# A change to a kernel

A Trainium2 kernel in raw Bass. Each change is traced through the code before it is run; then its result is given, and at the end why.

## The inputs

From the reference program:

~~~python
D_MODEL = 1024
BATCH = 1
SEQ = 512
DEPTH = 2
DEC_BATCH = 8
DEC_SEQ = 1
PAST_LEN = 2048
PAGE_SIZE = 128
N_META = 16
N_MIXERS = 2
N_ATTN_LAYERS = (DEPTH + 1) // 2
N_SSD_LAYERS = DEPTH // 2
N_HEADS = 16
HEAD_DIM = D_MODEL // N_HEADS
N_KV_HEADS = 4
N_IDX_HEADS = 8
IDX_DIM = 64
TOPK_MAX = 256
Q_BLOCK = 128
Q_DIM = N_HEADS * HEAD_DIM
KV_DIM = N_KV_HEADS * HEAD_DIM
QI_DIM = N_IDX_HEADS * IDX_DIM
ATTN_IN_DIM = Q_DIM + 2 * KV_DIM + QI_DIM + IDX_DIM + N_IDX_HEADS
D_INNER = 2 * D_MODEL
SSD_HEAD_DIM = 64
SSD_HEADS = D_INNER // SSD_HEAD_DIM
SSD_GROUPS = 4
HEADS_PER_GROUP = SSD_HEADS // SSD_GROUPS
D_STATE = 128
CONV_W = 4
CONV_DIM = D_INNER + 2 * SSD_GROUPS * D_STATE
SSD_IN_DIM = D_INNER + CONV_DIM + SSD_HEADS
CHUNK = 128
FFN_HIDDEN = 2816
EPS = 1e-6
kernel_name = 'dsa_ssd_macaron_meta_hybrid_step'
~~~

The reference program's inputs, by name, type and shape:

~~~text
x_prompt: float32 [1, 512, 1024]
x_sample: float32 [8, 1, 1024]
cache_k: float32 [1, 161, 128, 4, 64]
cache_v: float32 [1, 161, 128, 4, 64]
cache_kidx: float32 [1, 161, 128, 64]
page_table: int32 [8, 16]
state_ssm: float32 [1, 8, 32, 64, 128]
state_conv: float32 [1, 8, 3, 3072]
meta_tokens: float32 [16, 1024]
norm_ffn_a: float32 [2, 1024]
w_ffn_a_in: float32 [2, 1024, 5632]
w_ffn_a_out: float32 [2, 2816, 1024]
norm_mix: float32 [2, 1024]
norm_ffn_b: float32 [2, 1024]
w_ffn_b_in: float32 [2, 1024, 5632]
w_ffn_b_out: float32 [2, 2816, 1024]
w_attn_in: float32 [1, 1024, 2120]
q_norm: float32 [1, 64]
k_norm: float32 [1, 64]
kidx_norm: float32 [1, 64]
w_attn_out: float32 [1, 1024, 1024]
w_ssd_in: float32 [1, 1024, 5152]
conv_w: float32 [1, 4, 3072]
conv_b: float32 [1, 3072]
dt_bias: float32 [1, 32]
a_log: float32 [1, 32]
d_skip: float32 [1, 32]
gate_norm: float32 [1, 2048]
w_ssd_out: float32 [1, 2048, 1024]
~~~

## The kernel

This version passes the check below. Parts that the changes do not touch are left out, as marked.

~~~python
from contextlib import ExitStack
import numpy as np
import concourse.bass as bass
from concourse import mybir
F32 = mybir.dt.float32
F32R = mybir.dt.float32r
BF16 = mybir.dt.bfloat16
I32 = mybir.dt.int32
U32 = mybir.dt.uint32
ALU = mybir.AluOpType
ACT = mybir.ActivationFunctionType
AX = mybir.AxisListType
# ... lines 13 to 16 left out
META, SEQ, S = 16, 512, 8
# ... lines 18 to 39 left out
BIG = 1e30
GONE = -3e38
# ... lines 42 to 46 left out
def _section(name, count):
    SECTIONS.append((name, sum(c for _, _, c in SECTIONS), count))
# ... lines 49 to 60 left out
BASE = {name: base for name, base, _ in SECTIONS}
COUNT = {name: count for name, _, count in SECTIONS}
# ... lines 63 to 65 left out
class Chain:
# ... lines 67 to 76 left out
    def after(self, n):
        self.eng.wait_ge(self.sem, n)
# ... lines 79 to 85 left out
def build(nc, I, O, upto=99):
# ... lines 87 to 116 left out
    dve_chain, pool_chain, act_chain = sem("dve_chain"), sem("pool_chain"), sem("act_chain")
# ... lines 118 to 126 left out
    bias = sb("bias", [P, 4, T], F32, core_ctx)
# ... lines 128 to 214 left out
    def chunks(eng, count, body, chain=None, per=0):
# ... lines 216 to 231 left out
        def load(i, u, wait=True):
# ... lines 233 to 370 left out
    def dve_normed_out(dve, chain, section, dst, k, count, first=0, tiles=2):
# ... lines 372 to 399 left out
    def pool_sumsq(pool, chain, k, section, tiles=1):
# ... lines 401 to 450 left out
        base = BASE[section] + first
        lo = META if section == "ssd_in" and first == 13 else kept_from(section)
        def body(i, u, norm=None):
            n, slot = base + u, (base + u) % 2
            pe.wait_ge(epilogue_done, i + (n + 1))
            pe.wait_ge(wl_ready, i + (n + 1))
            for kt in range(DT):
                if norm is not None and kt == (NORM_AT if norm else NORM_AT + 1):
                    pe_norm(pe, norm)
                ready(kt)
                for t in range(tiles):
                    c = (kt * 2 + t) * P
                    for w, x in ((wh, xh), (wh, xl), (wl, xh)):
                        for h in range(2):
                            mm = nc.tensor.matmul(acc[:, slot * 4 + 2 * t + h, 0:(N - lo) // 2], w[:, slot, c:c + P],
                                                  x[:, kt, half_of(lo, h)],
                                                  start=(kt == 0 and w is wh and x is xh),
                                                  stop=(kt == DT - 1 and w is wl))
            mm.then_inc(chunk_done, 1)
        count = COUNT[section] if count is None else count
        if norm is None:
            chunks(pe, count, body)
            return
        body(0, 0, norm)
        pe.wait_ge(std_ready, norm + 1)
        body(0, 1)
        with pe.Fori(1, count // 2) as i:
            for u in range(2):
                body(i * 2, u)
    def pe_singles(pe, section, kts, rh, rl, ready):
        base, lo = BASE[section], kept_from(section)
        def body(i, u):
            n, slot = base + u, (base + u) % 2
            pe.wait_ge(epilogue_done, i + (n + 1))
            pe.wait_ge(wl_ready, i + (n + 1))
            for kt in range(kts):
                ready(kt)
                for w, xlow in ((wh, False), (wh, True), (wl, False)):
                    for h in range(2):
                        x = (rl if xlow else rh)(kt)[:, half_of(lo, h)]
                        mm = nc.tensor.matmul(acc[:, slot * 4 + h, 0:(N - lo) // 2], w[:, slot, kt * P:(kt + 1) * P], x,
                                              start=(kt == 0 and w is wh and not xlow),
                                              stop=(kt == kts - 1 and w is wl))
            mm.then_inc(chunk_done, 1)
        chunks(pe, COUNT[section], body)
    def pe_ffn(pe, f, k):
        for g, kts in enumerate(GROUPS):
            pe_pairs(pe, f"in{f}{g}", lambda kt: pe.wait_ge(xl_ready, DT * k + kt + 1), norm=None if g else k)
            pe_singles(pe, f"out{f}{g}", kts, lambda kt: gh[:, kt], lambda kt: gl[:, kt],
                       lambda kt: pe.wait_ge(g_ready, GBASE[f, g] + kt + 1 + CREDIT))
    def ffn_norm_k(f):
        return NORM[f"ffn{f}"]
    kic_loaded, att_in_done = sem("kic_loaded"), sem("att_in_done")
    sp_keys_loaded = [sem("sp_keys_loaded0"), sem("sp_keys_loaded1")]
    pool_loaded = [sem("pool_loaded0"), sem("pool_loaded1")]
    kv_used = sem("kv_used")
    rows_ready = sem("rows_ready")
    consts = sem("consts")
    headsq, headsum, headstd = sem("headsq"), sem("headsum"), sem("headstd")
    turned, turned_copied = sem("turned"), sem("turned_copied")
    dots_done, relu_done, wsum_done = sem("dots_done"), sem("relu_done"), sem("wsum_done")
    sdots_done, sdots_read = sem("sdots_done"), sem("sdots_read")
    count_asked, count_done = sem("count_asked"), sem("count_done")
    sscore_done, sscore_copied = sem("sscore_done"), sem("sscore_copied")
    sside = sem("sside")
    sraw_done, sraw_ready = sem("sraw_done"), sem("sraw_ready")
    qk_done, neg_ready, exp_done = sem("qk_done"), sem("neg_ready"), sem("exp_done")
    pt_done, pt_ready, pv_done = sem("pt_done"), sem("pt_ready"), sem("pv_done")
    mqk_done, mneg_ready, msub_ready, mexp_done = sem("mqk_done"), sem("mneg_ready"), sem("msub_ready"), sem("mexp_done")
    mt_done, mpt_ready, o_done, o_copied = sem("mt_done"), sem("mpt_ready"), sem("o_done"), sem("o_copied")
    rinv_ready, rt_done, rt_ready, r_done, r_used = (sem("rinv_ready"), sem("rt_done"), sem("rt_ready"), sem("r_done"),
                                                     sem("r_used"))
    first_asked, first_done, first_ready = sem("first_asked"), sem("first_done"), sem("first_ready")
    vpad_ready, spart_done, spart_ready = sem("vpad_ready"), sem("spart_done"), sem("spart_ready")
    spv_done, so_ready = sem("spv_done"), sem("so_ready")
    at_xh, at_xl = sem("at_xh"), sem("at_xl")
    sexp_asked, sexp_done = sem("sexp_asked"), sem("sexp_done")
    dve_side = sem("dve_side")
    headrinv, headspread, headread = sem("headrinv"), sem("headspread"), sem("headread")
    spread_ready = sem("spread_ready")
# ... lines 531 to 537 stand in the diff
    SKEYS = NPG + 1
    def wide(ap, w):
        return ap[:, 0:2, 0:w // 2] if w > 512 else ap[:, 0:1, 0:w]
    def flat(ap, w):
        return ap[:, 0:w].rearrange("p (a n) -> p a n", a=2 if w > 512 else 1)
    def half_rows(b):
        return slice(b * HD, (b + 1) * HD)
    def page_of(eng, s, g):
        return eng.value_load(pages[0:1, ds(s * NPG + g, 1)], min_val=0, max_val=POOL - 1)
    def sp_index_pages(sp, g):
        for s in range(S):
            pg = page_of(sp, s, g)
            half = (s % 2) * HD
            dst = kic[half:half + HD, s // 2, ds(g, 1), :].rearrange("p a c -> p (a c)")
            src = I["kidx"][ds(pg, 1)].rearrange("a p c -> p (a c)")
            sp.dma_start(dst, src).then_inc(kic_loaded, 16)
    def sp_keys(sp):
        with sp.Fori(0, S // 2) as i:
            for q in range(2):
                for g in range(NPG // 2):
                    pg = page_of(sp, i * 2 + q, g)
                    if g == 0:
                        sp.wait_ge(kv_used, i * 2 + (q + 1))
                    sp.dma_start(kv[:, q, g * 256:(g + 1) * 256],
                                 I["kpages"][ds(pg, 1)].rearrange("a p c -> p (a c)")).then_inc(sp_keys_loaded[q], 16)
    def pool_keys_values(pool):
        pool.wait_ge(rows_ready, 2)
        krows = I["kpages"].rearrange("a p c -> (a p) c")
        vrows = I["vpages"].rearrange("a (q r) c -> (a q) (r c)", q=8)
        for s in range(S):
            pool.wait_ge(kv_used, s + 1)
            for g in range(NPG // 2, NPG):
                n = s * NPG + g
                nc.gpsimd.indirect_dma_start(kv[:, s % 2, g * 256:(g + 1) * 256], None, krows,
                                             bass.IndirectOffsetOnAxis(krow[:, n:n + 1], 0)).then_inc(pool_loaded[s % 2], 16)
        for s in range(S):
            pool.wait_ge(kv_used, S + s + 1)
            nc.gpsimd.indirect_dma_start(kv[:, s % 2], None, vrows,
                                         bass.IndirectOffsetOnAxis(vrow[:, s:s + 1], 0)).then_inc(pool_loaded[s % 2], 16)
    def pe_attention(pe):
        pe.wait_ge(epilogue_done, BASE["attn_out"] + CREDIT)
        for s in range(S):
            for t in range(VT2):
                c = s * 256 + t * P
                mm = nc.tensor.matmul(acc[0:1, c // 512, c % 512:c % 512 + P], hT[:, V0 + t, T + s:T + s + 1], ident[:],
                                      start=True, stop=True)
        mm.then_inc(turned, 1)
        for c, first, m in VBLOCKS:
            for t in range(VT2):
                nc.tensor.transpose(acc[0:m, 4 + c // 2, (c % 2) * 256 + t * P:(c % 2) * 256 + (t + 1) * P],
                                    hT[:, V0 + t, first:first + m], ident[:])
            first, m = (first, m) if c < 4 else (T, S)
            nc.tensor.transpose(acc[0:m, 7, c * NIH:(c + 1) * NIH],
                                hT[HD:HD + NIH, KI0, first:first + m],
                                ident[HD:HD + NIH, HD:HD + NIH])
        mm = nc.tensor.matmul(acc[:, 7, 64:96], swap[:], hT[:, QI0:QI0 + QIT, T:N], start=True, stop=True)
        mm.then_inc(turned, 1)
        pe.wait_ge(turned_copied, 1)
        for n, t in enumerate(NORMED):
            pe.wait_ge(headsq, n + 1)
            w = pick[:, PICK - 2 * n:PICK - 2 * n + HROWS]
            for h in range(2):
                mm = nc.tensor.matmul(acc[0:HROWS, h, 0:H], w, scr[:, n % 4, h * H:(h + 1) * H],
                                      start=(n == 0), stop=(n == len(NORMED) - 1))
            mm.then_inc(headsum, 1)
        pe.wait_ge(turned_copied, 5)
        mm = nc.tensor.matmul(acc[:, 7, 128:192], ones[0:S, :], wsel[:].rearrange("p s h -> p (s h)"), start=True, stop=True)
        mm.then_inc(turned, 1)
        kicf = kic[:].rearrange("p s g c -> p s (g c)")
        def cached_dots(s0):
            for g in range(NPG):
                for s in (s0, s0 + 1):
                    half = (s % 2) * HD
                    c = (s // 2) * P + g * NIH
                    mm = nc.tensor.matmul(acc[:, 4 + s % 2, c:c + NIH], kicf[half:half + HD, s // 2, g::NPG],
                                          qis[half:half + HD, s, :], start=True, stop=True)
            mm.then_inc(sdots_done, 2)
        pe.wait_ge(kic_loaded, 16 * S * NPG)
        cached_dots(0)
        for i, n in enumerate(SPREADS):
# ... lines 618 to 640 left out
        for j, q0, w in QTILES:
# ... lines 642 to 726 left out
        def meta_qk(k):
            j, a = PACKS[k]
            q0 = QTILES[j - 1][1]
# ... lines 730 to 740 left out
        def qk(n):
            j, a, r = PAIRS[n]
            q0, w = QTILES[j - 1][1], P * j
# ... lines 744 to 768 left out
        def meta_turn(k):
            pe.wait_ge(mexp_done, k + 1)
            if k + 1 < len(PACKS):
# ... lines 772 to 775 left out
        def meta_pv(k):
            a = PACKS[k][1]
# ... lines 778 to 839 left out
    def act_attention(act):
# ... lines 841 to 848 left out
        for j, q0, w in QTILES:
# ... lines 850 to 890 left out
        def out_copy(k):
            j, a = PACKS[k]
            q0 = QTILES[j - 1][1]
# ... lines 894 to 920 left out
        act.wait_ge(r_used, len(PACKS))
        for t in range(QT):
            nc.scalar.activation(xh[:, t], hT[:, t], ACT.Copy).then_inc(at_xh, 1)
    def dve_attention(dve, chain):
# ... lines 925 to 983 left out
        for j, q0, w in QTILES:
# ... lines 985 to 1008 left out
        for e in range(2):
            dots = acc[0:1, 6 + e, e * 256:e * 256 + 32].rearrange("p (s h) -> p s h", h=NIH)
            chain.link(nc.vector.scalar_tensor_tensor(
                own.rearrange("p (s e h) -> p s e h", e=2, h=NIH)[:, :, e], dots, 0.0,
                wib[0:1].rearrange("p (s e) h -> p s e h", e=2)[:, :, e], ALU.max, ALU.mult))
        chain.link(nc.vector.tensor_reduce(scs[0:1, :, NPG], own.rearrange("p (s h) -> p s h", s=S), AX.X, ALU.add))
        chain.link(nc.vector.tensor_scalar(scs[:], scs[:], 0.0, None, ALU.add))
        bits = scs[:].bitcast(I32)
        chain.link(nc.vector.tensor_scalar(kmask[:], bits, 31, -2 ** 31, ALU.arith_shift_right, ALU.bitwise_or))
        chain.link(nc.vector.tensor_tensor(keys[:], bits, kmask[:], ALU.bitwise_xor))
        ukeys, umask = keys[:].bitcast(U32), kmask[:].bitcast(U32)
        chain.link(nc.vector.tensor_scalar(umask, ukeys, 16, None, ALU.logical_shift_right))
        chain.link(nc.vector.tensor_copy(khi[:], umask))
        chain.link(nc.vector.tensor_scalar(umask, ukeys, 0xFFFF, None, ALU.bitwise_and))
        nc.vector.tensor_copy(klo[:], umask).then_inc(sdots_read, 1)
        dve.wait_ge(sdots_read, 1)
        chain.link(nc.vector.memset(cand[:], 2.0 ** 15))
        dve.wait_ge(first_asked, 1)
        nc.vector.tensor_copy(mask0[:], acc[:, 3, 0:META]).then_inc(dve_side, 1)
        groups = acc[:, 3, 256:512].rearrange("p (a b d) -> p a b d", a=2, b=2)
        inb = in_block[:].rearrange("p (r b) -> p r b", b=2)
        for a in range(2):
            ins = nc.vector.tensor_tensor(vpad[a], groups[:, a].unsqueeze(1).broadcast_to([P, REP, 2, HD]),
                                          inb.unsqueeze(3).broadcast_to([P, REP, 2, HD]), ALU.mult)
            ins.then_inc(vpad_ready if a else dve_side, 1)
        dve.wait_ge(vpad_ready, 1)
        s0 = acc[:, 2, 0:2 * META].rearrange("p (a m) -> p a m", a=2)
        chain.link(nc.vector.scalar_tensor_tensor(neg0[:], s0, -QSCALE, mask0[:].unsqueeze(1).broadcast_to([P, 2, META]),
                                                  ALU.mult, ALU.subtract))
        chain.link(nc.vector.tensor_reduce(min0[:], neg0[:], AX.X, ALU.min))
        nc.vector.tensor_tensor(neg0[:], neg0[:], min0[:].unsqueeze(2).broadcast_to([P, 2, META]), ALU.subtract
                                ).then_inc(first_ready, 1)
        hit = prod.rearrange("p s g h -> p (s g h)")[:, 0:S * SKEYS].rearrange("p (s g) -> p s g", s=S)
        def over_groups(ap):
            return ap.unsqueeze(2).broadcast_to([P, S, SKEYS])
        taken = chosen = None
        for j, q0, w in QTILES:
            row = bias[:, j - 1, 0:w]
            def largest():
                if taken:
                    chain.after(taken)
                return chain.mark(nc.vector.max(top8[:], row))
            def take_away(found):
                chain.after(found)
                return chain.mark(nc.vector.match_replace(row, top8[:], row, GONE))
            for r in range(0, TOPK_P // 8, 2):
                n = ((j - 1) * (TOPK_P // 8) + r) // 2
                b = 15 - n % 16
                found = largest()
                if n == 1:
                    dve.wait_ge(first_done, 1)
                    chain.link(nc.vector.tensor_reduce(sum0[:], neg0[:], AX.X, ALU.add))
                    chain.link(nc.vector.reciprocal(sum0[:], sum0[:]))
                    nc.vector.tensor_tensor(neg0[:], neg0[:], sum0[:].unsqueeze(2).broadcast_to([P, 2, META]), ALU.mult
                                            ).then_inc(first_ready, 2)
                if chosen:
                    chain.after(chosen)
                hits = chain.mark(nc.vector.tensor_tensor(hit, khi[:], over_groups(cand[:]), ALU.is_ge))
                taken = take_away(found)
                chain.after(hits)
                with nc.allow_low_precision(reason="counts up to 17 are exact in bfloat16"):
                    nc.vector.tensor_reduce(cnt_b[:], hit, AX.X, ALU.add).then_inc(count_asked, 1)
                found = largest()
                dve.wait_ge(count_done, n + 1)
                stepped = chain.mark(nc.vector.tensor_scalar(step[:], acc[:, 7, 0:S], TOPK_S - 0.5, 2.0 ** b,
                                                             ALU.is_ge, ALU.mult))
                taken = take_away(found)
                chain.after(stepped)
                chosen = chain.mark(nc.vector.scalar_tensor_tensor(
                    cand[:], step[:], -(2.0 ** (b - 1)) if b else -1.0, cand[:], ALU.add, ALU.add))
                if n == 15:
                    chain.after(chosen)
                    chain.link(nc.vector.tensor_tensor(hit, khi[:], over_groups(cand[:]), ALU.subtract))
                    chain.link(nc.vector.tensor_scalar(hit, hit, -1.0, 1.0, ALU.max, ALU.min))
                    nc.vector.scalar_tensor_tensor(khi[:], hit, 65536.0, klo[:], ALU.mult, ALU.add).then_inc(dve_side, 1)
                    chosen = chain.mark(nc.vector.memset(cand[:], 2.0 ** 15))
            chain.after(taken)
            picked = chain.mark(nc.vector.tensor_scalar(row, row, GONE / 1.5, -BIG, ALU.is_gt, ALU.mult))
            if j == 1:
                chain.after(picked)
                diag = bias[:, 0, q0:w]
                nc.vector.tensor_tensor(diag, diag, negm[:], ALU.add).then_inc(dve_side, 1)
            taken = None
        chain.after(chosen)
        smax3 = smax[:].rearrange("p (s h) -> p s h", s=S)
        gt = klo
        def sample_threshold():
            chain.link(nc.vector.tensor_tensor(gt[:], khi[:], over_groups(cand[:]), ALU.is_gt))
            with nc.allow_low_precision(reason="counts up to 17 are exact in bfloat16"):
                nc.vector.tensor_reduce(cnt_b[:], gt[:], AX.X, ALU.add).then_inc(count_asked, 1)
            chain.link(nc.vector.tensor_tensor(rank[:], khi[:], over_groups(cand[:]), ALU.is_equal))
            with nc.allow_low_precision(reason="counts up to 16 are exact in bfloat16"):
                nc.vector.tensor_reduce(tie_b[:], rank[:, :, 0:NPG], AX.X, ALU.add).then_inc(count_asked, 1)
            chain.link(nc.vector.memset(khi[:, :, 0], 0.0))
            for g in range(NPG):
                chain.link(nc.vector.tensor_tensor(khi[:, :, g + 1], khi[:, :, g], rank[:, :, g], ALU.add))
        def sample_mask():
            dve.wait_ge(count_done, 34)
            chain.link(nc.vector.tensor_scalar(step[:], acc[:, 7, 0:S], -1.0, float(TOPK_S), ALU.mult, ALU.add))
            chain.link(nc.vector.tensor_tensor(khi[:, :, 0:NPG], khi[:, :, 0:NPG], acc[:, 7, 16:16 + S].unsqueeze(2).broadcast_to(
                [P, S, NPG]), ALU.add))
            chain.link(nc.vector.tensor_scalar(khi[:, :, NPG], acc[:, 7, 32:32 + S], 1.0, None, ALU.mult))
            chain.link(nc.vector.tensor_tensor(khi[:], khi[:], over_groups(step[:]), ALU.is_lt))
            chain.link(nc.vector.tensor_tensor(khi[:], khi[:], rank[:], ALU.mult))
            chain.link(nc.vector.tensor_tensor(khi[:], khi[:], gt[:], ALU.add))
            chain.link(nc.vector.tensor_scalar(khi[:], khi[:], 1.0, BIG, ALU.subtract, ALU.mult))
            dve.wait_ge(sscore_copied, S + 1)
            chain.link(nc.vector.tensor_tensor(Ss[:], Ss[:], khi[:].unsqueeze(3).broadcast_to([P, S, SKEYS, NH]), ALU.add))
            nc.vector.tensor_reduce(smax3, Ss[:].rearrange("p s g h -> p s h g"), AX.X, ALU.max).then_inc(sside, 1)
        def sample_max():
            dve.wait_ge(sscore_done, S + 1)
            chain.link(nc.vector.tensor_reduce(srow[:], acc[:, 7, P:2 * P], AX.X, ALU.max))
            nc.vector.tensor_scalar(sdiag[:], ident[:], srow[:, 0:1], None, ALU.mult).then_inc(sside, 1)
        def sample_less_max():
            dve.wait_ge(sscore_done, S + 2)
            top = acc[:, 7, 2 * P:3 * P].rearrange("p (s h) -> p s h", s=S)
            for s in range(S):
                ins = nc.vector.tensor_tensor(Ss[:, s], Ss[:, s], top[:, s].unsqueeze(1).broadcast_to([P, SKEYS, NH]), ALU.subtract)
                ins.then_inc(sexp_asked, 1)
        def sample_sum():
            dve.wait_ge(sexp_done, 1)
            nc.vector.tensor_reduce(smax3, Ss[:].rearrange("p s g h -> p s h g"), AX.X, ALU.add).then_inc(sside, 1)
        def sample_scale():
            dve.wait_ge(sscore_done, S + 3)
            nc.vector.reciprocal(srinv[:].rearrange("p s h -> p (s h)"), acc[:, 7, 3 * P:4 * P]).then_inc(sside, 1)
        SAMPLE_STEPS = {0: sample_threshold, 1: sample_mask, 3: sample_max, 4: sample_less_max, 6: sample_sum, 7: sample_scale}
        def meta_masked(k):
            j, a = PACKS[k]
            dve.wait_ge(mqk_done, 2 * k + 2)
            if k >= 2:
                dve.wait_ge(mt_done, k - 1)
            nc.vector.scalar_tensor_tensor(mneg[:, k % 2], acc[:, 6, 0:P].rearrange("p (i m) -> p i m", m=META), -QSCALE,
                                           bias[:, j - 1, 0:META].unsqueeze(1).broadcast_to([P, 2 * REP, META]),
                                           ALU.mult, ALU.subtract).then_inc(mneg_ready, 1)
            dve.wait_ge(mneg_ready, k + 1)
            chain.link(nc.vector.tensor_reduce(mmin[:, k % 2], mneg[:, k % 2], AX.X, ALU.min))
        def masked(u):
            j, a, r = PAIRS[u // 2]
            i, w = 2 * r + u % 2, P * j
            pos = 8 * a + i
            dve.wait_ge(qk_done, u + 1)
            if u >= 6:
                dve.wait_ge(pt_done, u - 5)
            nc.vector.tensor_tensor_reduce(sp3[:, u % 6, 0:w], acc[:, u % 2, 0:w], bias[:, j - 1, META:META + w],
                                           -QSCALE, mmin[:, u // 8 % 2, i:i + 1], ALU.add, ALU.min,
                                           accum_out=rowmin[:, pos:pos + 1]).then_inc(neg_ready, 1)
        def meta_less_min(k):
            a = PACKS[k][1]
            dve.wait_ge(neg_ready, 8 * k + 8)
            nc.vector.tensor_tensor(mneg[:, k % 2], mneg[:, k % 2],
                                    rowmin[:, 8 * a:8 * a + 8].unsqueeze(2).broadcast_to([P, 2 * REP, META]), ALU.subtract
                                    ).then_inc(msub_ready, 1)
        def copy_turned(u):
            j = PAIRS[u // 2][0]
            dve.wait_ge(pt_done, u + 1)
            if u >= 4:
                dve.wait_ge(pv_done, u // 2 - 1)
            nc.vector.tensor_copy(pt4[:, u % 4, 0:P * j], acc[:, 2 + u % 2, 0:P * j]).then_inc(pt_ready, 1)
        def total(k):
            a = PACKS[k][1]
            dve.wait_ge(mexp_done, k + 1)
            dve.wait_ge(exp_done, 8 * k + 8)
            if k >= 2:
                dve.wait_ge(rt_done, k - 1)
            chain.link(nc.vector.tensor_reduce(msum[:], mneg[:, k % 2], AX.X, ALU.add))
            chain.link(nc.vector.tensor_tensor(msum[:], msum[:], rsum[:, 8 * a:8 * a + 8], ALU.add))
            nc.vector.reciprocal(rinv[:, k % 2], msum[:]).then_inc(rinv_ready, 1)
        def scale_out(k):
            j, a = PACKS[k]
            q0 = QTILES[j - 1][1]
# ... lines 1179 to 1873 left out
    def _(sp):
# ... lines 1875 to 1923 left out
    def _(act):
# ... lines 1925 to 1955 left out
    def _(dve):
        chain = Chain(dve, dve_chain)
# ... lines 1958 to 1989 left out
    def _(pool):
        chain = Chain(pool, pool_chain)
# ... lines 1992 to 2009 left out
    def _(pe):
# ... lines 2011 to 2103 left out
~~~

## The check

Each version is built for the chip and then run in the instruction-level simulator with its race detector on. The run must end, and the outputs must be finite and agree with the reference within bounds. A version can fail by a data race, a semaphore race, a deadlock, NaN or inf, wrong values, a read of memory that it has not written, or a refusal by the build. The simulator fills memory that was never written with NaN and refuses most reads of bytes that still belong to an earlier tile. The race detector takes semaphore waits and drains, with what follows from them, as order. Queue order serves between TensorE's matmuls and transposes, except in the row-tile case below; on another engine it does not order a compute instruction's write after an earlier compute instruction's read, whatever the distance. It also counts as data races, when nothing orders them, two engines on one PSUM bank and 32-partition quadrant, reads included; two matmuls from different row tiles of one tiling mode into one bank and quadrant; and two Pool instructions in which different Q7 cores both read or both write the same 16 partitions, the cores being counted from each operand's start partition. A wait on an engine's compute instruction covers its earlier compute instructions. Most reads of SBUF or PSUM bytes last written under another tensor's name are refused, padding included.

## Change 1, to the kernel above

~~~diff
--- before.py
+++ after.py
@@ -531,7 +531,7 @@
     SPREADS = [0, 1, "kid"] + list(range(2, len(NORMED)))
     spread = bias[:].rearrange("p a n -> p (a n)")[0:HROWS, 0:HROWS * HD]
     QTILES = [(j, META + (j - 1) * P, META + j * P) for j in range(1, 5)]
-    PACKS = [(j, a) for j, _, _ in QTILES for a in range(2)]
+    PACKS = [(j, a) for j, _, _ in reversed(QTILES) for a in range(2)]
     PAIRS = [(j, a, r) for j, a in PACKS for r in range(REP)]
     VBLOCKS = [(c, META + c * P, P) for c in range(4)] + [(4, 0, META)]
     QSCALE = HD ** -0.5
~~~

### Trace

1. The diff has one hunk. `PACKS` changes from (1,0),(1,1),(2,0)…(4,1) to (4,0),(4,1),(3,0),(3,1),(2,0),(2,1),(1,0),(1,1). `PAIRS` is built from it. `QTILES` keeps its order, so the index-score and top-k loops still run j = 1..4. Affected indices: j, q0 and w in the printed meta, qk, mask, turn and output helpers, and the rows of `bias` they read. No shape, semaphore or allocation changes.

2. Do the semaphore counts move? There are 8 packs, and `meta_less_min` waits for `neg_ready` 8*k+8, so a pack has 8 units and 4 pairs. The total is 32 pairs and 64 units in either order. `mqk_done` 2*k+2, `pt_done` u+1, `pv_done` u//2-1 and `exp_done` 8*k+8 use ordinal k or u, not j. Trips u=0, u=32 and u=63 wait for `qk_done` 1, 33 and 64 as before. The printed counts close.

3. Do the slots still fit? At u=0, `sp3[:, 0, 0:512]` and `acc[:, 0, 0:512]` are used. 512 fp32 values are 2048 bytes, one full bank. `copy_turned(0)` fills `pt4[:, 0, 0:512]` from bank 2. At u=63, j=1 gives width 128. Each unit reads the width it wrote in the same trip, so stale tails are not read by the printed lines. Pack parity still gives a = k % 2, and the `rowmin` range 8*a is unchanged.

4. Does each pack pick its own mask row? `meta_masked(0)` now reads `bias[:, 3, 0:META]`, and `masked(0)` reads `bias[:, 3, 16:528]`. Row 3 was made for j=4 with w = 16+512 = 528. The last pack reads `bias[:, 0, 16:144]`, which has the diagonal added in the `if j == 1` branch. The values belong to the right tile, and each query tile's softmax is independent of the others. Wrong values do not follow.

5. What orders the write of row 3 before its first read? The last write is `picked = chain.mark(nc.vector.tensor_scalar(row, row, GONE / 1.5, -BIG, ...))` at j=4. A mark gives a count to wait for later; `chain.after(picked)` stands only under `if j == 1`. The following wait is `chain.after(chosen)`. At j=4, `chosen` was marked in the last r trip, before `picked`. If that count is c, `picked` is c+1. The wait for c leaves `picked` open.

6. Does `meta_masked(0)` bring a wait of its own? It has `dve.wait_ge(mqk_done, 2)`, which counts TensorE matmuls; the `if k >= 2` wait is skipped. Then the `scalar_tensor_tensor` reads `bias[:, 3, 0:16]`. The printed PE and ACT waits show no dependence on `picked`. The Trainium skill's VectorE page says that the DRAIN does not make a same-engine read-after-write safe, so queue position does not close this.

7. Was the same gap open before? The first read was then `bias[:, 0, 0:16]`. Its `picked` at j=1 was awaited explicitly, and many chain waits followed. The diagonal add touches columns 16:144, first read in `masked`, after `dve.wait_ge(mneg_ready, 1)`, which covers the add. Row 3 was first read at k=6, after many completed VectorE instructions. Reversing moves that read to the front.

8. Could another instruction stand between? `sample_threshold` starts with a `chain.link`. A link ends with a wait, since `min0` is read by an unchained instruction directly after its link; it would cover `picked`. It is keyed 0 in `SAMPLE_STEPS`, but the caller is left out. If it runs before `meta_masked(0)`, the gap closes; if it runs inside or after pack 0, the gap stays. `masked(0)` is safe either way through `mneg_ready`.

9. Remaining places: `diag` for row 0 is now read last and is covered. The final `act.wait_ge(r_used, len(PACKS))` still waits for 8. `scale_out` and `out_copy` take q0 from their own pack, with bodies partly left out; no printed line ties them to ascending j. TensorE's first qk now needs all four key blocks; the lines that would show their readiness are left out.

10. Counts, slots and values close. The riskiest access is the read of `bias[:, 3, 0:16]` in `meta_masked(0)`, one count past the only printed wait. With the usual order, meta mask first and sample step within the pack, it is an unordered read after a write on VectorE. The forecast is a data race, with a pass left possible by the unseen caller.

Verdict before the run: it fails with a data race (chance of passing: 34 in 100).

### Result

The version failed with a data race.

~~~text
RaceCondition: Single-core race (core 0)
READ(bias) without proper synchronization with prior op WRITE(bias) which is DVE instruction #539, but this READ is only synchronized with DVE instructions through #538.
Prior Instruction I-4879 : DVE TensorScalarPtr wait:S[dve_chain]>=253 out=[dt.float32@bias_set+1584:[[2112, 128], [1, 528]]] in=[dt.float32@bias_set+1584:[[2112, 128], [1, 528]], -200000000000000000000000000000000000000, -1000000000000000000000000000000] op0=AluOpType.is_gt reverse0=False op1=AluOpType.mult reverse1=False apply_transpose=False is_tensor_scalar_addr=False is_scalar_tensor_tensor=False is_tensor_tensor_scan=False negate_second_output=False  update:S[dve_chain]++1
Current Instruction I-4882 : DVE TensorScalarPtr wait:S[mqk_done]>=2 out=[dt.float32@mneg_set:[[256, 128], [1, 128]]] in=[dt.float32@acc_set+3072:[[4096, 128], [1, 128]], -0.125, dt.float32@bias_set+1584:[[2112, 128], [0, 8], [1, 16]]] op0=AluOpType.mult reverse0=False op1=AluOpType.subtract reverse1=False apply_transpose=False is_tensor_scalar_addr=False is_scalar_tensor_tensor=True is_tensor_tensor_scan=False negate_second_output=False  update:S[mneg_ready]++1
~~~

## Trying a fix

Step 5 found this: DVE instruction #539 is j=4's `picked`, and `chain.after(chosen)` covers only #538. I-4882 is `meta_masked(0)` reading row 3 at offset 1584. The repair must await `picked` before any pack; the wait after the loop serves every pack order.

~~~diff
--- before.py
+++ after.py
@@ -1090,5 +1090,5 @@
                 nc.vector.tensor_tensor(diag, diag, negm[:], ALU.add).then_inc(dve_side, 1)
             taken = None
-        chain.after(chosen)
+        chain.after(picked)
         smax3 = smax[:].rearrange("p (s h) -> p s h", s=S)
         gt = klo
~~~

`picked` is marked after the last `chosen` on the same chain, so its count covers both, `cand` included, and the reads of row 3 come after the write. The wait asks only for an increment already issued on VectorE, so it cannot deadlock. The remaining risk is in left-out lines: key readiness for a first pack of width 512, or query offsets and banks that rely on ascending j, whose fault the first message could have hidden. Chance of passing: 73 in 100.

The patched version passed the check.

The pass confirms that the missing wait was the fault and that no left-out line hid a second one from the check; the patched version was not run on a chip. The patch cures: `picked` carries the later count of the same chain, so nothing that `chosen` covered is lost, and the reversed order stays. It gives up only the chance to start the code after the loop before `picked` completes. `meta_masked(0)` could hold the wait instead.

## Why change 1 failed

The rule is the check's: a read after a write on VectorE needs a wait or a drain that covers the write. The Trainium skill's VectorE page agrees, but its stale `tensor_copy` concerned a tile's tail, and its other case a `[P,1]` operand; here the first 16 of 528 columns are read, behind a matmul wait. Whether a chip would read stale values here is unclear, and the failing version was not run on one. Before the change, an explicit wait protected row 0, and later chain waits protected row 3.

The trace in hindsight. The forecast was right, and by the real cause. Steps 5 and 6 decided it, and both hold: one counts the wait as one short, the other names the read.

Step 8 left open whether `sample_threshold` runs before `meta_masked(0)`, since the caller is left out. The result settles it: nothing waited on covers the write before the read. Step 10 leaned on a guess about that order, and the part it needed, no covering step before the first meta mask, held. Step 9's doubt about key readiness rested on left-out lines. The patched version keeps the reversed order and passed, so the check finds no second fault there.

To carry over. When the order of consumers is reversed against that of producers, find the last producer's write and check that some wait or drain covers that write before the new first read, even on the same VectorE queue; a wait on a mark made just before it is one short.
